# A change to a kernel

A Trainium2 kernel in raw Bass. Each change is traced through the code before it is run; then its result is given, and at the end why.

## The inputs

From the reference program:

~~~python
D_MODEL = 1024
BATCH = 1
SEQ = 256
DEPTH = 1
D_PLE = 256
D_MIX = D_MODEL
S5_WIDTH = D_MIX // 2
S5_GROUP = 16
S5_GROUPS = S5_WIDTH // S5_GROUP
S5_STATE = 64
RWKV_WIDTH = D_MIX - S5_WIDTH
RWKV_HEAD = 64
RWKV_HEADS = RWKV_WIDTH // RWKV_HEAD
D_IN = S5_WIDTH + 3 * RWKV_WIDTH
DECAY_LORA = 64
ICLR_LORA = 64
GATE_LORA = 128
RWKV_GN_EPS = 64e-5
N_EXPERTS = 32
TOP_K = 4
D_FF = D_MODEL
SWIGLU_LIMIT = 7.0
SWIGLU_ALPHA = 1.702
MOE_BLOCK = 256
RMS_EPS = 1e-6
LAMBDA_RE_MAX = -1e-4
kernel_name = 'hybrid_s5_rwkv7_moe_ple_layer'
~~~

The reference program's inputs, by name, type and shape:

~~~text
x: float32 [1, 256, 1024]
p: float32 [1, 1, 256, 256]
norm_mix_g: float32 [1, 1024]
w_in: float32 [1, 1024, 2048]
s5_lam_re: float32 [1, 32, 64]
s5_lam_im: float32 [1, 32, 64]
s5_log_dt: float32 [1, 32]
s5_b_re: float32 [1, 32, 64, 16]
s5_b_im: float32 [1, 32, 64, 16]
s5_c_re: float32 [1, 32, 16, 64]
s5_c_im: float32 [1, 32, 16, 64]
s5_d: float32 [1, 512]
s5_w_glu: float32 [1, 512, 512]
rwkv_mu_rkv: float32 [1, 3, 512]
rwkv_mu_wag: float32 [1, 3, 1024]
rwkv_w0: float32 [1, 512]
rwkv_w1: float32 [1, 1024, 64]
rwkv_w2: float32 [1, 64, 512]
rwkv_a0: float32 [1, 512]
rwkv_a1: float32 [1, 1024, 64]
rwkv_a2: float32 [1, 64, 512]
rwkv_g1: float32 [1, 1024, 128]
rwkv_g2: float32 [1, 128, 512]
rwkv_k_k: float32 [1, 512]
rwkv_k_a: float32 [1, 512]
rwkv_r_k: float32 [1, 8, 64]
rwkv_ln_w: float32 [1, 512]
rwkv_ln_b: float32 [1, 512]
w_out: float32 [1, 1024, 1024]
norm_moe_g: float32 [1, 1024]
router_w: float32 [1, 1024, 32]
router_b: float32 [1, 32]
exp_w_gate: float32 [1, 32, 1024, 1024]
exp_b_gate: float32 [1, 32, 1024]
exp_w_up: float32 [1, 32, 1024, 1024]
exp_b_up: float32 [1, 32, 1024]
exp_w_down: float32 [1, 32, 1024, 1024]
exp_b_down: float32 [1, 32, 1024]
norm_ple_g: float32 [1, 1024]
ple_w_proj: float32 [1, 256, 1024]
ple_w_gate: float32 [1, 1024, 1024]
final_norm_g: float32 [1024]
~~~

## The kernel

This version passes the check below. Parts that the changes do not touch are left out, as marked.

~~~python
from contextlib import ExitStack
import numpy as np
import concourse.bass as bass
from concourse import mybir
P = 128
T = 256
D = 1024
KD = D // P
W = 512
FT = W // P
TT = T // P
CH = 64
# ... lines 13 to 15 left out
E = 32
# ... lines 17 to 48 left out
C_PICK = C_E32 + E
NCONST = C_PICK + E
# ... lines 51 to 57 left out
def constants():
# ... lines 59 to 74 left out
    c[:, C_E32:C_E32 + E] = np.arange(E)
    c[:, C_PICK:C_PICK + E] = (p[:, None] % E == np.arange(E)[None, :]) & (p[:, None] // E != 1)
    return c
def layer(nc, io):
    with ExitStack() as ctx:
        def sb(name, shape, dt=F32):
            return ctx.enter_context(nc.sbuf_tensor(name, shape, dt))
        def sem(name):
            return ctx.enter_context(nc.semaphore(name))
# ... lines 84 to 109 left out
        xT, sq, hT, dh = feat(31, 2), feat(33, 2), feat(35, 2), feat(33, 2)
# ... lines 111 to 139 left out
        KA, RB, RK = units(6), units(7), units(28)
        yT = feat(45)
        yc, ysq, yrs = feat(44), feat(38), feat(40)
        ys5 = feat(25)
        mix_s5, mix_rw = feat(24), feat(35)
        x_tok = un(31, 2).rearrange("p (t d) -> p t d", d=D)
        x2 = x_tok
        wout = [un(8 + 2 * c, 2).rearrange("p (k n) -> p k n", n=D) for c in range(4)]
        ring = [un(a, RUN).rearrange("p (k n) -> p k n", n=D) for a in RING]
        win = [un(2 * c, 2).rearrange("p (k n) -> p k n", n=T) for c in range(8)]
        pT = lora_hidden.rearrange("p (k t) -> p k t", k=2)
        wproj = un(29, 2).rearrange("p (k n) -> p k n", n=D)
        router = un(41)[:, 0:KD * E].rearrange("p (k e) -> p k e", k=KD)
        x2T = un(27, 2).rearrange("p (k t) -> p k t", k=KD)
        logits = [banks[6][:, 0:E], banks[7][:, 0:E]]
        ssq, inv = small[:, 0:TT], small[:, TT:2 * TT]
        rbias = bb[:, 0, 0:E]
        head_pair = head_ones[:, 0:P:CH]
        norms, rest_mu = u0[:, 0:4 * TT * 2], u0[:, 32:32 + 2 * FT].rearrange("p (m f) -> p m f", f=FT)
        xn, xres = (un(33), un(34)), (un(36), un(35))
        parts = un(24, 3).bitcast(BF16).rearrange("p (t q d) -> p t q d", t=TT, q=3)
        bias_rest, bias_parts = (un(34), un(46)), un(39).bitcast(BF16).rearrange("p (m d) -> p m d", m=2)
        bias_down = un(42)[:, 0:D // 2]
        def by_run(row):
            return row.rearrange("p (c k m) -> p c m k", k=GROUP, m=P)
# ... lines 165 to 171 stand in the diff
            "built", "padded", "taps_done", "taps_ready", "g_turned", "g_copied",
            "stacked", "ustack_ready", "mag_ready", "table_arg", "table_ready", "into_done", "phase_off",
            "phase_on", "s5_out_done", "s5_y", "s5_gelu", "glu_done", "glu_sig", "mix_s5_ready",
            "kk_ready", "kk_squared", "kk_summed", "decay_ready", "exp_ready", "scaled", "rk_ready",
            "rk_summed", "bonus_ready", "scores_done", "scores_copied", "turn_done", "turned", "y_turned",
            "w_done", "w_copied", "xy_done", "xy_ready", "mo_ready",
            "u0_done", "u0_ready", "u_done", "u_ready", "state_done", "state_ready", "y_done", "y_copied",
# ... lines 179 to 185 stand in the diff
        chunk_in = [sem(f"chunk_in{c}") for c in range(NSLOT)]
        def chain(eng, name):
            n = [0]
            def link(ins):
                n[0] += 1
                ins.then_inc(s[name], 1)
                eng.wait_ge(s[name], n[0])
            return link
        def mm(out, lhsT, rhs, start, stop):
            return nc.tensor.matmul(out, lhsT, rhs, start=start, stop=stop, skip_group_check=True)
        def pair(out, lhsT, rhs, start=True, stop=True):
            for h in range(2):
                a = slice(h * CH, (h + 1) * CH)
                last = mm(out[a], lhsT[a], rhs[a], start, stop)
            return last
        OUT_BANK = (2, 3, 0, 1)
        SCORE_BANK = (4, 6, 0, 4, 6)
        INTO_BANK = ((2, 3), (6, 7))
        LORA_BANK = (5, 2, 5)
        def turn_x2(t, half):
            for k in range(4 * half, 4 * half + 4):
                last = nc.tensor.transpose(banks[4 + half][:, (k % 4) * P:(k % 4 + 1) * P], x2[:, t, k * P:(k + 1) * P], ident)
            return last
        order = [4, 5, 0, 1, 2, 3, 6, 7]
        at_place = [order.index(q) + 1 for q in range(8)]
        expert_weights = [io["exp_w_gate"], io["exp_w_up"], io["exp_w_down"]]
        def chunk_src(c, e):
            w = expert_weights[c // (KD // RUN)]
            k = RUN * (c % (KD // RUN))
            g = k // GROUP * GROUP
            rows = w[bass.ds(e, 1), g * P:(g + GROUP) * P, :].rearrange("o (p k) n -> p o k n", k=GROUP)
            return rows[:, :, k - g:k - g + RUN, :].rearrange("p o k n -> p (o k n)")
        def slot(c):
            return un(RING[c], RUN)
        with nc.Block() as block:
# ... lines 221 to 227 stand in the diff
                    if n == 1:
                        sp.dma_start(lora1[:, :, :], io["lora1"].rearrange("(k p) n -> p k n", p=P)).then_inc(s["lora_in"], 16)
                        sp.dma_start(lora2[:, :], io["lora2"]).then_inc(s["lora_in"], 16)
                        sp.dma_start(con[:, :], io["consts"]).then_inc(s["consts_in"], 16)
                sp.dma_start(wglu[:, :, :], io["w_glu"].rearrange("(k p) n -> p k n", p=P)).then_inc(s["glu_in"], 16)
                sp.wait_ge(s["proj_done"], 8)
                wo = io["w_out"].rearrange("(c k p) n -> c p k n", p=P, k=2)
                sp.dma_start(wout[3][:, :, :], wo[3]).then_inc(wout_in, 16)
# ... lines 236 to 241 stand in the diff
                sp.wait_ge(s["scaled"], 3)
                for c in (0, 4, 5):
                    sp.dma_start(slot(c), chunk_src(c, 0)).then_inc(chunk_in[c], 16)
                sp.wait_ge(s["lora2_done"], 6)
                sp.dma_start(pT[:, :, :], io["pT"].rearrange("(k p) t -> p k t", p=P)).then_inc(p_in, 16)
# ... lines 247 to 261 stand in the diff
                sp.dma_start(x_tok[:, :, :], io["x"].rearrange("(t p) d -> p t d", p=P)).then_inc(s["x_in"], 16)
                for c in (1,):
# ... lines 264 to 269 stand in the diff
                pool.dma_start(cc[:, 1, :], io["s5_c_im"]).then_inc(s["s5_in"], 16)
                pool.wait_ge(s["proj_done"], at_place[0])
                nc.gpsimd.memset(EL, 1.0).then_inc(s["pool_set"], 1)
                pool.wait_ge(s["pool_set"], 1)
# ... lines 274 to 290 stand in the diff
                A = nc.scalar.activation
                def clear(a, n):
                    A(un(a, n), par[:, NPARAM:NPARAM + 1].to_broadcast([P, n * UNIT]), ACT.Copy, scale=0.0).then_inc(s["pads_clear"], 1)
                act.wait_ge(s["eps_ready"], 1)
                clear(45, 1)
                clear(16, 1)
# ... lines 297 to 304 stand in the diff
                act.wait_ge(s["s5_vector"], 2)
                A(s5p[:, 7, :], s5p[:, 5, :], ACT.Sin)
                A(s5p[:, 8, :], s5p[:, 5, :], ACT.Sin, scale=0.5).then_inc(s["s5_scalar"], 1)
                act.wait_ge(s["rms_summed"], 1)
                A(root, banks[7][:, 0:T], ACT.Sqrt, bias=par[:, NPARAM:NPARAM + 1], scale=1.0 / D).then_inc(s["rms_root"], 1)
                clear(17, 1)
                for a in (18, 20, 22):
                    clear(a, 2)
                def half(g):
                    return slice(g * CH, (g + 1) * CH), slice(g * 16, (g + 1) * 16)
                act.wait_ge(s["s5_in"], 64)
                act.wait_ge(s["pads_clear"], 1)
                for m in range(2):
                    for g in range(2):
                        a, o = half(g)
                        A(cpad[a, m, :, o], cc[a, m, :].rearrange("p (j c) -> p j c", c=16), ACT.Copy, scale=(1.0, -1.0)[m]).then_inc(s["cpad_ready"], 1)
                def copy_proj(n):
                    q = order[n]
                    act.wait_ge(s["proj_done"], n + 1)
                    src = banks[n % 2][:, :].rearrange("p (f t) -> p f t", t=T)
                    if q < 2:
                        dst = uP[:, 2 * q:2 * q + 2].rearrange("p f s k -> p f k s")
                        src = src.rearrange("p f (k s) -> p f k s", s=SUB)
                    else:
                        dst = raw["rkv"[(q - 2) // 2]][:, 2 * (q % 2):2 * (q % 2) + 2, :]
# ... lines 330 to 412 left out
                for j in range(4):
                    a = slice(32 * j, 32 * j + 32)
# ... lines 415 to 421 left out
                for lev in range(LEVELS):
# ... lines 423 to 425 left out
                    if 1 <= lev <= 3:
                        for b in range(2):
                            act.wait_ge(s["turn_done"], 2 * lev + b - 1)
                            A((Bs, Ks, Vs)[lev - 1][:, 8 * b:8 * b + 8, :], banks[b].rearrange("p (u t) -> p u t", t=CH), ACT.Copy).then_inc(s["turned"], 1)
                act.wait_ge(s["s5_y"], 4)
                A(ys5[:, :, :], ys5[:, :, :], ACT.Gelu_apprx_tanh).then_inc(s["s5_gelu"], 1)
                for c in range(NCH):
                    act.wait_ge(s["u0_done"], c + 1)
                    A(u0[:, :], banks[0][:, 0:FT * CH], ACT.Copy).then_inc(s["u0_ready"], 1)
                    if c == 3:
                        act.wait_ge(s["centred"], 1)
                        A(ysq[:, :, 0:P], yc[:, :, 0:P], ACT.Square).then_inc(s["y_squared"], 1)
                    act.wait_ge(s["u_done"], c + 1)
                    A(uu[:, :], banks[1][:, 0:FT * CH], ACT.Copy).then_inc(s["u_ready"], 1)
                    act.wait_ge(s["y_done"], c + 1)
                    if c == 0:
                        act.wait_ge(s["w_done"], 2 * LEVELS)
                    A(yT[:, :, c * CH:(c + 1) * CH], banks[5][:, 0:FT * CH].rearrange("p (f t) -> p f t", t=CH), ACT.Copy).then_inc(s["y_copied"], 1)
                    if c < 2:
                        b = c
                        act.wait_ge(s["glu_done"], b + 1)
                        act.wait_ge(s["s5_y"], 4)
                        A(mix_s5[:, 2 * b:2 * b + 2, :], banks[2 + b].rearrange("p (f t) -> p f t", t=T), ACT.Sigmoid).then_inc(s["glu_sig"], 1)
                for t in range(TT):
                    o = slice(t * P, (t + 1) * P)
                    if t:
                        act.wait_ge(s["centred"], 2)
                        A(ysq[:, :, o], yc[:, :, o], ACT.Square).then_inc(s["y_squared"], 1)
                    act.wait_ge(s["head_averaged"], 2 * t + 2)
                    A(yrs[:, :, o], banks[7].rearrange("p (f t) -> p f t", t=P), ACT.Sqrt,
                      bias=par[:, NPARAM + 1:NPARAM + 2], scale=1.0 / CH).then_inc(s["var_root"], 1)
# ... lines 457 to 463 stand in the diff
                        for k in range(KD):
                            act.wait_ge(s["x2_turned"], k // 4 + 1)
                            last = A(x2T[:, k, 0:P], banks[4 + k // 4][:, (k % 4) * P:(k % 4 + 1) * P], ACT.Copy, scale=prm("g_moe")[:, k:k + 1])
                        last.then_inc(s["x2T_ready"], 1)
            @block.vector
            def _(dve):
                link = chain(dve, "dve_chain")
                V = nc.vector
                tt, ts, stt = V.tensor_tensor, V.tensor_scalar, V.scalar_tensor_tensor
                def reduce_angle(dst, turns, arg):
                    link(ts(turns, arg, INV_2PI, ROUND, ALU.mult, ALU.add))
                    link(ts(turns, turns, -ROUND, None, ALU.add))
                    link(stt(dst, turns, -PI_A, arg, ALU.mult, ALU.add))
                    link(stt(dst, turns, -PI_B, dst, ALU.mult, ALU.add))
                V.memset(ones_early, 1.0)
                V.memset(par[:, NPARAM:NPARAM + 1], 1e-6)
                V.memset(par[:, NPARAM + 1:NPARAM + 2], 64e-5).then_inc(s["eps_ready"], 1)
                dve.wait_ge(s["params_in"], 16)
                for m, name in enumerate(("mu_k", "mu_v")):
                    last = ts(rest_mu[:, m, :], prm(name), -1.0, 1.0, ALU.mult, ALU.add)
                last.then_inc(s["eps_ready"], 1)
                lre, lim = s5p[:, 1, :], prm("lam_im")
                dve.wait_ge(s["params_in"], 16)
                link(ts(lre, prm("lam_re"), -1e-4, None, ALU.min))
                dve.wait_ge(s["s5_scalar"], 1)
                tt(s5p[:, 2, :], lre, s5p[:, 0, :], ALU.mult).then_inc(s["s5_vector"], 1)
                link(tt(s5p[:, 3, :], lim, s5p[:, 0, :], ALU.mult))
                reduce_angle(s5p[:, 5, :], s5p[:, 6, :], s5p[:, 3, :])
                ts(s5p[:, 5, :], s5p[:, 5, :], PI, -PI, ALU.min, ALU.max).then_inc(s["s5_vector"], 1)
                dve.wait_ge(s["s5_vector"], 2)
# ... lines 494 to 501 stand in the diff
                    tt(raw["k"][:, 2 * n:2 * n + 2, :], banks[n][:, :].rearrange("p (f t) -> p f t", t=T),
                       root[:, None, :].to_broadcast([P, 2, T]), ALU.mult).then_inc(s["proj_copied"], 1)
                dve.wait_ge(s["rms_root"], 1)
                link(V.reciprocal(root, root))
                dve.wait_ge(s["x_scaled"], KD)
                tt(hT[:, :, :], x_gain[:, :, :], root[:, None, :].to_broadcast([P, KD, T]), ALU.mult).then_inc(s["h_ready"], 1)
                dve.wait_ge(s["h_ready"], 1)
                tt(dh[:, :, 1:T], hT[:, :, 0:T - 1], hT[:, :, 1:T], ALU.subtract)
                link(ts(dh[:, :, 0:1], hT[:, :, 0:1], -1.0, None, ALU.mult))
                for n, (dst, mu) in enumerate(((xw, "mu_w"), (xa, "mu_a"), (xg, "mu_g"))):
                    if n:
                        copy_normed(n - 1)
                    for k in range(KD):
                        m = stt(dst[:, k, :], dh[:, k, :], prm(mu)[:, k:k + 1], hT[:, k, :], ALU.mult, ALU.add)
                    m.then_inc(s["mixed"], 1)
                dve.wait_ge(s["s5_scalar"], 3)
                sh2, cs, zre, den, ca, cb, cr, ci = (s5p[:, i, :] for i in (9, 10, 11, 12, 13, 14, 17, 18))
                pr, pi = power[:, 0], power[:, 1]
                lbr, lbi = pr[:, 1, :], pi[:, 1, :]
                V.memset(pr[:, 0, :], 1.0)
                V.memset(pi[:, 0, :], 0.0)
                tt(ca, lre, lre, ALU.mult)
                tt(cb, lim, lim, ALU.mult)
                link(tt(sh2, s5p[:, 8, :], s5p[:, 8, :], ALU.mult))
                link(tt(den, ca, cb, ALU.add))
# ... lines 527 to 536 left out
                link(tt(ci, cr, ci, ALU.subtract))
# ... lines 538 to 542 left out
                link(tt(pr[:, 2, :], ca, cb, ALU.subtract))
# ... lines 544 to 548 left out
                tt(pr[:, 3:5, :], pr[:, 3:5, :], coef[:, 0, 0:2, :], ALU.subtract)
# ... lines 550 to 555 left out
                tt(coef[:, 0], coef[:, 0], coef[:, 2], ALU.subtract)
                link(tt(coef[:, 1], coef[:, 1], coef[:, 3], ALU.add))
                def products(prod, wr, wi, x):
# ... lines 559 to 564 left out
                    link(tt(a, a, b, ALU.subtract))
# ... lines 566 to 568 left out
                dve.wait_ge(s["s5_in"], 64)
                products(gprod, coef[:, 0], coef[:, 1], bb)
                def phase_off(H):
                    o = slice(8 * H, 8 * H + 8)
# ... lines 573 to 575 left out
                    if H:
                        dve.wait_ge(s["phase_on"], H)
# ... lines 578 to 584 left out
                    tt(zs[1], zs[1], hs[H][1], ALU.subtract).then_inc(s["phase_off"], 1)
                def phase_on(H):
                    o = slice(8 * H, 8 * H + 8)
# ... lines 588 to 599 left out
                    tt(hs[H][0], zs[0], zs[1], ALU.subtract).then_inc(s["phase_on"], 1)
# ... lines 601 to 604 left out
                def token_shift(name, dst):
                    src = raw[name]
                    tt(tmp[:, :, 1:T], src[:, :, 0:T - 1], src[:, :, 1:T], ALU.subtract)
# ... lines 608 to 625 left out
                tt(lw, Lc, lw, ALU.subtract).then_inc(s["decay_ready"], 1)
# ... lines 627 to 636 left out
                dve.wait_ge(s["consts_in"], 16)
# ... lines 638 to 650 left out
                tt(bh, kb, Lc, ALU.mult).then_inc(s["scaled"], 1)
                dve.wait_ge(s["proj_done"], at_place[2])
                tt(kh, k2, Lc, ALU.mult).then_inc(s["scaled"], 1)
# ... lines 654 to 659 left out
                tt(rt, rr, EL, ALU.mult).then_inc(s["scaled"], 1)
                V.memset(state[:, :], 0.0)
                phase_off(0)
                phase_on(0)
# ... lines 664 to 672 left out
                for m, (dst, mask) in enumerate(((X, C_SU1), (Mx, None), (KA, C_SU), (RB, C_UI), (RK, C_UI))):
# ... lines 674 to 693 left out
                def value_and_bonus():
                    dve.wait_ge(s["proj_copied"], 8)
                    add_shifted(1, "v", vv).then_inc(s["scaled"], 1)
                    dve.wait_ge(s["scaled"], 4)
# ... lines 698 to 700 left out
                    m.then_inc(s["bonus_ready"], 1)
                for lev in range(LEVELS):
# ... lines 703 to 709 left out
                        tt(d, d, banks[6 + b].rearrange("p (u t) -> p u t", t=CH), ALU.add).then_inc(s["xy_ready"], 1)
                        if lev < LEVELS - 1:
                            dve.wait_ge(s["xy_ready"], 2 * lev + b + 1)
                            turn_x(b).then_inc(s["y_turned"], 1)
                    if lev == 0:
                        value_and_bonus()
                    if lev == 1:
                        phase_on(1)
                    if lev:
                        s5_y(lev - 1)
                def glu_gate(b):
                    dve.wait_ge(s["glu_sig"], b + 1)
                    tt(mix_s5[:, 2 * b:2 * b + 2, :], mix_s5[:, 2 * b:2 * b + 2, :], ys5[:, 2 * b:2 * b + 2, :], ALU.mult).then_inc(s["mix_s5_ready"], 1)
                def centre(t):
                    o = slice(t * P, (t + 1) * P)
                    dve.wait_ge(s["head_averaged"], 2 * t + 1)
                    stt(yc[:, :, o], banks[6].rearrange("p (f t) -> p f t", t=P), -1.0 / CH, yT[:, :, o], ALU.mult, ALU.add).then_inc(s["centred"], 1)
                def normalise(t):
                    o = slice(t * P, (t + 1) * P)
                    dve.wait_ge(s["centred"], t + 1)
                    dve.wait_ge(s["var_root"], t + 1)
                    link(V.reciprocal(yrs[:, :, o], yrs[:, :, o]))
                    link(tt(yc[:, :, o], yc[:, :, o], yrs[:, :, o], ALU.mult))
                    for i in range(FT):
                        m = ts(yc[:, i, o], yc[:, i, o], prm("ln_w")[:, i:i + 1], prm("ln_b")[:, i:i + 1], ALU.mult, ALU.add)
# ... lines 735 to 740 stand in the diff
                    link(tt(state[:, :], banks[4][:, 0:FT * CH], state[:, :], ALU.add))
                    tt(state[:, :].rearrange("p (f v) -> p f v", v=CH), state[:, :].rearrange("p (f v) -> p f v", v=CH),
# ... lines 743 to 748 stand in the diff
                normalise(1)
                dve.wait_ge(s["x_in"], 16)
                def residual(n):
                    o = slice((n % 2) * 512, (n % 2 + 1) * 512)
                    dve.wait_ge(s["out_done"], n + 1)
                    tt(x2[:, n // 2, o], x_tok[:, n // 2, o], banks[OUT_BANK[n]][:, :], ALU.add).then_inc(s["x2_ready"], 1)
                residual(0)
                residual(1)
                dve.wait_ge(s["x2_root"], 1)
                link(V.reciprocal(inv[:, 0:1], inv[:, 0:1]))
                link(ts(by_run(xn[0]), plain(x2[:, 0, :]), inv[:, 0:1], None, ALU.mult))
                residual(2)
                link(V.tensor_copy(parts[:, 0, 0, :], xn[0]))
                link(tt(xres[0], xn[0], parts[:, 0, 0, :], ALU.subtract))
                link(V.tensor_copy(parts[:, 0, 1, :], xres[0]))
                tt(xres[0], xres[0], parts[:, 0, 1, :], ALU.subtract)
                residual(3)
            @block.tensor
            def _(pe):
                pe.wait_ge(s["eps_ready"], 1)
                for _ in range(20):
                    mm(banks[0][:, 0:P], ones_early, ones_early, True, True)
                for k in range(KD):
                    pe.wait_ge(s["sq_ready"], k // 4 + 1)
                    last = mm(banks[7][:, 0:T], ones_early, sq[:, k, :], k == 0, k == KD - 1)
# ... lines 774 to 780 stand in the diff
                    for f in range(2):
                        for k in range(KD):
                            if n == 0 and f == 0:
                                pe.wait_ge(s["x_scaled"], k + 1)
                            last = mm(banks[n % 2][:, f * T:(f + 1) * T], win[q][:, k, f * P:(f + 1) * P], (hT if n > 1 else x_gain)[:, k, :], k == 0, k == KD - 1)
                    last.then_inc(s["proj_done"], 1)
                def kernel_taps():
                    pe.wait_ge(s["cpad_ready"], 4)
                    pe.wait_ge(s["padded"], 4)
                    pe.wait_ge(s["padded"], 12)
                    pe.wait_ge(s["consts_in"], 16)
                    pe.wait_ge(s["lora2_copied"], 4)
                    pe.wait_ge(s["lora_hidden_ready"], 2)
                    for g in range(FT):
                        for m in range(2):
                            for n, width in ((0, 32), (1, 96)):
                                for i in range(4):
                                    j, a, o = 4 * g + i, slice(32 * i, 32 * i + 32), P * g + 32 * n
                                    out = banks[7][a, o:o + width].rearrange("p (n c) -> p n c", c=32)
                                    rhs = opad[m][:, 0:SUB - 1, j, :] if n else cpad[:, m, j:j + 1, :]
                                    last = mm(out, gfirst[:, m, j, :], rhs, g == 0 and m == 0 and n == 0, m == 1)
                    last.then_inc(s["taps_done"], 1)
                def turn_g(m):
                    pe.wait_ge(s["padded"], 4)
                    pe.wait_ge(s["lora2_copied"], 6)
# ... lines 806 to 812 left out
                def stack_u():
                    pe.wait_ge(s["proj_copied"], at_place[1])
                    for b in range(2):
                        pe.wait_ge(s["g_copied"], 5 + b)
                        for j in range(8 * b, 8 * b + 8):
                            a = slice(32 * (j % 4), 32 * (j % 4) + 32)
# ... lines 819 to 832 left out
                def s5_out(g):
# ... lines 834 to 838 left out
                    pe.wait_ge(s["phase_on"], g // 2 + 1)
# ... lines 840 to 852 left out
                pe.wait_ge(s["lora_in"], 32)
# ... lines 854 to 864 left out
                def lora_second_wa():
                    pe.wait_ge(s["lora_hidden_ready"], 1)
                    for n in range(2):
                        for i in (2 * n, 2 * n + 1):
                            for m in range(2):
                                a = slice(m * CH, (m + 1) * CH)
# ... lines 871 to 888 left out
                pe.wait_ge(s["consts_in"], 16)
                pe.wait_ge(s["kk_squared"], 1)
                pe.wait_ge(s["lora2_copied"], 6)
                for n in range(4 * TT):
                    tok = slice(n // FT * P, (n // FT + 1) * P)
# ... lines 894 to 915 left out
                for m, (l, r, needs) in enumerate(((bh, at, 1), (at, bh, 1), (kh, at, 2), (bh, rt, 3), (kh, rt, 3))):
                    pe.wait_ge(s["scaled"], needs)
# ... lines 918 to 931 left out
                def turn(n):
                    if n == 0:
                        pe.wait_ge(s["bonus_ready"], 1)
                    pe.wait_ge(s["scaled"], 4)
                    for b in range(2):
                        if n:
                            pe.wait_ge(s["turned"], 2 * n - 2 + b + 1)
                        for u in range(8 * b, 8 * b + 8):
                            last = pair(banks[b][:, (u % 8) * CH:(u % 8 + 1) * CH], fm((bh, kh, vv)[n], u), con[:, C_ID2:C_ID2 + CH])
                        last.then_inc(s["turn_done"], 1)
# ... lines 942 to 965 left out
                pe.wait_ge(s["turned"], 6)
                pe.wait_ge(s["bonus_ready"], 1)
                def glu(f):
                    if f == 0:
                        pe.wait_ge(s["s5_gelu"], 1)
                        pe.wait_ge(s["glu_in"], 32)
# ... lines 972 to 985 left out
                def project_out(t, halves, ks, first, last_part):
                    for hf in halves:
                        for n, k in enumerate(ks):
                            src = mix_s5[:, k, t * P:(t + 1) * P] if k < FT else mix_rw[:, k - FT, t * P:(t + 1) * P]
                            last = mm(banks[OUT_BANK[2 * t + hf]][:, :], src, wout[k // 2][:, k % 2, hf * 512:(hf + 1) * 512],
                                      first and n == 0, last_part and n == len(ks) - 1)
                        if last_part:
                            last.then_inc(s["out_done"], 1)
                tiles = [slice(i * CH, (i + 1) * CH) for i in range(FT)]
                for c in range(NCH):
                    if c:
                        pe.wait_ge(s["u0_ready"], c)
                    for i, o in enumerate(tiles):
# ... lines 999 to 1001 left out
                    for i, o in enumerate(tiles):
# ... lines 1003 to 1005 left out
                    for i, o in enumerate(tiles):
# ... lines 1007 to 1010 left out
                    for i, o in enumerate(tiles):
                        pair(banks[5][:, o], state[:, o], fm(rt, c * FT + i), False, False)
                    pe.wait_ge(s["u0_ready"], c + 1)
                    for i, o in enumerate(tiles):
                        last = pair(banks[1][:, o], X[:, c * FT + i, :], u0[:, o])
                    last.then_inc(s["u_done"], 1)
                    if c < NCH - 1:
                        for i, o in enumerate(tiles):
                            pair(banks[4][:, o], Ks[:, c * FT + i, :], Vs[:, c * FT + i, :], i == 0, False)
                    if c < 2:
                        glu(2 * c + 1)
                    else:
                        if c == 2:
                            pe.wait_ge(wout_in, 64)
                            pe.wait_ge(s["glu_sig"], 2)
                            pe.wait_ge(s["mix_s5_ready"], 2)
                        project_out(0, (c - 2,), range(FT), True, False)
                    if c == NCH - 1:
                        variance(0)
                    pe.wait_ge(s["u_ready"], c + 1)
                    if c < NCH - 1:
                        for i, o in enumerate(tiles):
                            last = pair(banks[4][:, o], Bs[:, c * FT + i, :], uu[:, o], False, True)
                        last.then_inc(s["state_done"], 1)
                    for i, o in enumerate(tiles):
                        last = pair(banks[5][:, o], uu[:, o], RB[:, c * FT + i, :], False, True)
                    last.then_inc(s["y_done"], 1)
# ... lines 1038 to 1045 stand in the diff
                    if t:
                        pe.wait_ge(s["x2_ready"], 2)
                        for half in range(2):
                            turn_x2(0, half).then_inc(s["x2_turned"], 1)
                    project_out(t, (1,), range(FT, KD), False, True)
                pe.wait_ge(s["x2T_ready"], 1)
                for k in range(KD):
                    mm(logits[0], x2T[:, k, 0:P], router[:, k, :], k == 0, k == KD - 1)
        experts(nc, io, ctx, arena, con, par, banks, ring, slot, chunk_in, chunk_src, p_in, pT, wproj, router, x2T, logits, turn_x2, inv, xn, xres, parts, by_run, plain, x2, bias_parts, bias_down, rbias)
def experts(nc, io, ctx, arena, con, par, banks, ring, slot, chunk_in, chunk_src, p_in, pT, wproj, router, x2T, logits, turn_x2, inv, xn, xres, parts, by_run, plain, x2, bias_parts, bias_down, rbias):
    def sb(name, shape, dt=F32):
        return ctx.enter_context(nc.sbuf_tensor(name, shape, dt))
    def un(i, n=1):
        return arena[:, i * UNIT:(i + n) * UNIT]
    def prm(name):
        a, n = PARAMS[name]
        return par[:, a:a + n]
    ident = con[:, C_ID:C_ID + P]
    ones = con[:, C_ONES:C_ONES + P]
    tri = con[:, C_TRI:C_TRI + P]
    HF = D // 2
    y = un(40)[:, 0:HF]
    xg = un(40)[:, HF:2 * HF].rearrange("p (k s) -> p k s", k=KD)
    gt = un(41)[:, 0:HF]
    up = un(41)[:, HF:2 * HF]
# ... lines 1071 to 1085 left out
    hot = un(38)[:, 512:512 + TT * TOPK * E].rearrange("p (t j e) -> p t j e", t=TT, j=TOPK)
    hotg = un(38)[:, 768:768 + TT * TOPK * E].rearrange("p (t j e) -> p t j e", t=TT, j=TOPK)
# ... lines 1088 to 1092 left out
    def sem(name):
        return ctx.enter_context(nc.semaphore(name))
    s = {n: sem("m_" + n) for n in (
        "gates_ready", "gates_turned", "gatesT_ready", "parted", "rest_ready", "ple_done", "ple_copied", "turned", "h_ready", "logits_done", "top_ready", "exp_ready",
# ... lines 1097 to 1103 left out
    def chain(eng, name):
        n = links.setdefault(name, [0])
        def link(ins):
            n[0] += 1
            ins.then_inc(s[name], 1)
            eng.wait_ge(s[name], n[0])
        return link
    ple = un(27, 2).rearrange("p (n d) -> p n d", d=HF)
    EARLY = 3
    def ple_proj(n, bank):
        t, hf = n // 2, n % 2
        for k in range(2):
            last = mm(bank[:, :], pT[:, k, t * P:(t + 1) * P], wproj[:, k, hf * HF:(hf + 1) * HF], k == 0, k == 1)
        return last
    with nc.Block() as block:
# ... lines 1119 to 1124 left out
        def _(act):
            for k in range(KD):
                act.wait_ge(s["turned"], k // 4 + 1)
# ... lines 1128 to 1145 left out
        def _(dve):
            link = chain(dve, "dve")
# ... lines 1148 to 1151 left out
            for i, name in enumerate(("actT_ready", "gT_done")):
# ... lines 1153 to 1156 left out
            tt(xres[1], xn[1], parts[:, 1, 0, :], ALU.subtract).then_inc(s["rest_ready"], 1)
# ... lines 1158 to 1170 left out
            every = [P, TT, TOPK, E]
            link(tt(hot[:, :, :, :], con[:, C_E32:C_E32 + E][:, None, None, :].to_broadcast(every),
# ... lines 1173 to 1175 left out
            tt(xres[1], xres[1], parts[:, 1, 1, :], ALU.subtract).then_inc(s["rest_ready"], 1)
# ... lines 1177 to 1186 left out
            tt(rank[:, :, :], rank[:, :, :], banks[4][:, 0:TT * E].rearrange("p (t e) -> p t e", t=TT), ALU.add)
            link(V.tensor_reduce(cnt[:, 0:1], banks[4][:, TT * E:TT * E + E], AX.X, ALU.max))
# ... lines 1189 to 1191 left out
            ts(nquad[:, 0:1], cnt[:, 1:2], float(E // QUAD), float(E // QUAD), ALU.mult, ALU.add)
            ts(nbase[:, 0:1], cnt[:, 1:2], float(E * NC), float((E - QUAD) * NC), ALU.mult, ALU.add)
        @block.tensor
        def _(pe):
            for half in range(2):
                turn_x2(1, half).then_inc(s["turned"], 1)
# ... lines 1198 to 1214 left out
            rows = [slice(n * E, (n + 1) * E) for n in range(4)]
# ... lines 1216 to 1220 left out
            for n in range(4):
                mm(banks[n][:, :], gatesT[rows[n], :], bias_down[rows[n], :], True, False)
    def scatter():
        for t in range(TT):
            for hf in range(2):
                a = slice(hf * 64, hf * 64 + 64)
                last = mm(banks[2 * t + hf][:, :], gT[a, t, :], y[a, :], False, True)
        return last
    GATE, UP, GAT, YB = banks[4], banks[5], banks[6], banks[7]
    def count(eng):
        return eng.value_load(nquad[0:1, 0:1], min_val=E // QUAD, max_val=MAX_PASS * E // QUAD)
    fin = un(33, 2).rearrange("p (t d) -> p t d", d=D)
    t2 = {n: sem("t_" + n) for n in (
        "fg_in", "scattered", "x3_ready", "squared", "root", "inverse", "ple_done", "turned", "h_ready",
        "gate_done", "sig_ready", "x4_ready", "squared2", "root2", "out_ready", "out")}
    fg = un(12)
    with nc.Block() as block:
        @block.sync
        def _(sp):
            n_quad = count(sp)
            base = sp.value_load(nbase[0:1, 0:1], min_val=(E - QUAD) * NC, max_val=(MAX_PASS * E - QUAD) * NC)
# ... lines 1242 to 1245 left out
            with sp.Fori(1, n_quad) as q:
                for i in range(QUAD * NC):
                    if i == 0 or (NSLOT + i) % NC == 0:
                        e = sp.snap((QUAD * q + ((NSLOT + i) // NC - QUAD)) % E)
                    refill(QUAD * NC * q - QUAD * NC, i, e)
            for i in range(QUAD * NC - NSLOT):
                refill(base, i, E - QUAD + (NSLOT + i) // NC)
            wg = io["ple_w_gate"].rearrange("(c k p) n -> c p k n", p=P, k=RUN)
# ... lines 1254 to 1257 left out
            sp.dma_start(fg[:, :], io["final_g"].to_broadcast([P, D])).then_inc(t2["fg_in"], 16)
# ... lines 1259 to 1273 left out
        def _(dve):
# ... lines 1275 to 1287 left out
            def expert(n):
                e = dve.snap(n % E)
                e_next = dve.snap((n + 1) % E)
# ... lines 1291 to 1317 left out
        def _(pe):
# ... lines 1319 to 1328 left out
            def expert(q, n, place):
                pe.wait_ge(s["xg_ready"], n + 1)
                pe.wait_ge(s["actT_ready"], n + 1)
                for m, (bank, done) in enumerate(((GATE, "gate_done"), (UP, "up_done"))):
                    for k in range(KD):
# ... lines 1334 to 1337 left out
                        for hf in range(2):
                            last = mm(bank[hf * 64:hf * 64 + 64, :], xg[:, k, :], ring[c][:, k % RUN, hf * HF:(hf + 1) * HF], k == 0, False)
# ... lines 1340 to 1342 left out
                    for hf in range(2):
                        last = mm(bank[hf * 64:hf * 64 + 64, :], pick, bias_parts[:, m, hf * HF:(hf + 1) * HF], False, True)
# ... lines 1345 to 1360 left out
                for k in range(KD):
# ... lines 1362 to 1365 left out
                    for hf in range(2):
                        last = mm(YB[hf * 64:hf * 64 + 64, :], actT[:, k % 4, k // 4, :], ring[c][:, k % RUN, hf * HF:(hf + 1) * HF], k == 0, k == KD - 1)
# ... lines 1368 to 1378 left out
    with nc.Block() as block:
        @block.vector
        def _(dve):
            link = chain(dve, "dve")
            def finish(t):
# ... lines 1384 to 1387 left out
                for hf in range(2):
                    o = slice(hf * HF, (hf + 1) * HF)
# ... lines 1390 to 1392 left out
            for t in range(TT):
                for hf in range(2):
                    dve.wait_ge(t2["scattered"], 2 * t + hf + 1)
                    o = slice(hf * HF, (hf + 1) * HF)
                    tt(fin[:, t, o], x2[:, t, o], banks[2 * t + hf][:, :], ALU.add).then_inc(t2["x3_ready"], 1)
            for n in range(4):
                t, kh = n // 2, n % 2
                dve.wait_ge(t2["turned"], n + 1)
# ... lines 1401 to 1404 left out
            for n in range(4):
                t, hf = n // 2, n % 2
                o = slice(hf * HF, (hf + 1) * HF)
# ... lines 1408 to 1416 left out
        def _(act):
# ... lines 1418 to 1424 left out
            for n in range(4):
                t, hf = n // 2, n % 2
                o = slice(hf * HF, (hf + 1) * HF)
# ... lines 1428 to 1430 left out
                if hf:
# ... lines 1432 to 1440 left out
        def _(pe):
            for t in range(TT):
                for hf in range(2):
                    a = slice(hf * 64, hf * 64 + 64)
                    mm(banks[2 * t + hf][:, :], gT[a, t, :], y[a, :], False, True).then_inc(t2["scattered"], 1)
            n_quad = count(pe)
            def gate(n, chunks):
                t, hf = n // 2, n % 2
                for c in chunks:
                    pe.wait_ge(chunk_in[c], 16 * QUAD * NC // NSLOT * n_quad + 16)
                    for k in range(RUN * c, RUN * c + RUN):
                        last = mm(banks[n][:, :], hT2[:, t, k, :], ring[c][:, k % RUN, hf * HF:(hf + 1) * HF], k == 0, k == KD - 1)
                return last
            ple_proj(3, banks[7]).then_inc(t2["ple_done"], 1)
            for n in range(4):
# ... lines 1456 to 1459 left out
                last.then_inc(t2["turned"], 1)
# ... lines 1461 to 1466 left out
        def _(sp):
            o = io["out"].rearrange("(t p) d -> p t d", p=P)
            for n in range(4):
                t, hf = n // 2, n % 2
                sp.wait_ge(t2["out_ready"], n + 1)
                sp.dma_start(o[:, t, hf * HF:(hf + 1) * HF], fin[:, t, hf * HF:(hf + 1) * HF]).then_inc(t2["out"], 16)
# ... lines 1473 to 1477 left out
def lay_out(a):
# ... lines 1479 to 1482 left out
    o["xT"] = np.ascontiguousarray(x.T)
# ... lines 1484 to 1501 left out
    o["router_b"] = f["router_b"].reshape(1, E)
    for n in ("exp_w_gate", "exp_w_up", "exp_w_down", "exp_b_gate", "exp_b_up", "exp_b_down", "ple_w_proj", "ple_w_gate"):
# ... lines 1504 to 1506 left out
def kernel(**inputs):
# ... lines 1508 to 1510 left out
    arrays, io = {}, {}
    for name, a in lay_out(inputs).items():
        a = np.ascontiguousarray(a)
        arrays["in_" + name] = a
        io[name] = nc.dram_tensor("in_" + name, a.shape, mybir.dt.from_np(a.dtype), kind="ExternalInput").ap()
    io["out"] = nc.dram_tensor("out_0", (T, D), F32, kind="ExternalOutput").ap()
    layer(nc, io)
    got = run_bass_kernel_spmd(nc, [arrays], core_ids=[0])
    return got.results[0]["out_0"].reshape(1, T, D)
~~~

## The check

Each version is built for the chip and then run in the instruction-level simulator with its race detector on. The run must end, and the outputs must be finite and agree with the reference within bounds. A version can fail by a data race, a semaphore race, a deadlock, NaN or inf, wrong values, a read of memory that it has not written, or a refusal by the build. The simulator fills memory that was never written with NaN and refuses most reads of bytes that still belong to an earlier tile.

## Change 1, to the kernel above

~~~diff
--- before.py
+++ after.py
@@ -165,7 +165,7 @@
         def plain(row):
             return row.rearrange("p (c m k) -> p c m k", k=GROUP, m=P)
         s = {n: sem(n) for n in (
-            "params_in", "consts_in", "s5_in", "xT_in", "lora_in", "glu_in", "x_in",
+            "params_in", "consts_in", "s5_in", "lora_in", "glu_in", "x_in",
             "eps_ready", "sq_ready", "rms_summed", "rms_root", "kk_norm", "shift_rest", "pool_set", "var_root", "x_scaled", "h_ready", "mixed", "proj_done", "proj_copied",
             "lora1_done", "lora_hidden_ready", "lora2_done", "lora2_copied",
             "s5_scalar", "s5_vector", "pads_clear", "cpad_ready",
@@ -179,7 +179,8 @@
             "head_averaged", "centred", "y_squared", "mix_rw_ready",
             "out_done", "x2_turned", "x2T_ready", "x2_ready", "x2_root",
             "dve_chain", "act_chain", "bias_split")}
-        win_in = [sem("win_in_u0"), sem("win_in_u1")] + [x for n in "rkv" for x in [sem("win_in_" + n)] * 2]
+        xT_in = [sem("xT_in_low"), sem("xT_in_high")]
+        win_in = [sem("win_in_u0"), sem("win_in_u1")] + [sem("win_in_r")] * 2 + [sem("win_in_k0"), sem("win_in_k1")] + [sem("win_in_v")] * 2
         wout_in = sem("wout_in")
         p_in = sem("p_in")
         bias_in = sem("bias_in")
@@ -221,7 +222,8 @@
             @block.sync
             def _(sp):
                 sp.dma_start(par[:, 0:NPARAM], io["params"]).then_inc(s["params_in"], 16)
-                sp.dma_start(xT[:, :, :], io["xT"].rearrange("(k p) t -> p k t", p=P)).then_inc(s["xT_in"], 16)
+                for hf in range(2):
+                    sp.dma_start(xT[:, 4 * hf:4 * hf + 4, :], io["xT"].rearrange("(k p) t -> p k t", p=P)[:, 4 * hf:4 * hf + 4, :]).then_inc(xT_in[hf], 16)
                 w = io["w_in"].rearrange("(k p) n -> p k n", p=P)
                 for n, q in enumerate(order):
                     sp.dma_start(win[q][:, :, :], w[:, :, q * T:(q + 1) * T]).then_inc(win_in[q], 16)
@@ -236,6 +238,15 @@
                 sp.wait_ge(s["rk_summed"], 1)
                 sp.dma_start(router[:, :, :], io["router_w"].rearrange("(k p) e -> p k e", p=P)).then_inc(s["glu_in"], 16)
                 sp.dma_start(wout[0][:, :, :], wo[0]).then_inc(wout_in, 16)
+                sp.wait_ge(s["scaled"], 4)
+                sp.wait_ge(s["phase_on"], 2)
+                sp.wait_ge(s["turn_done"], 2)
+                for m, b in enumerate(("exp_b_gate", "exp_b_up")):
+                    for r in range(P // E):
+                        sp.dma_start(bias_rest[m][r * E:(r + 1) * E, :], io[b]).then_inc(bias_in, 16)
+                for r in range(4):
+                    hf = r % 2
+                    sp.dma_start(bias_down[r * E:(r + 1) * E, :], io["exp_b_down"][:, hf * 512:(hf + 1) * 512]).then_inc(bias_in, 16)
                 sp.wait_ge(s["s5_out_done"], 4)
                 for c in (1, 2):
                     sp.dma_start(wout[c][:, :, :], wo[c]).then_inc(wout_in, 16)
@@ -247,15 +258,6 @@
                 sp.dma_start(rbias, io["router_b"].to_broadcast([P, E])).then_inc(p_in, 16)
                 sp.wait_ge(s["glu_done"], 2)
                 sp.dma_start(wproj[:, :, :], io["ple_w_proj"].rearrange("(k p) n -> p k n", p=P)).then_inc(p_in, 16)
-                sp.wait_ge(s["scaled"], 4)
-                sp.wait_ge(s["phase_on"], 2)
-                sp.wait_ge(s["turn_done"], 2)
-                for m, b in enumerate(("exp_b_gate", "exp_b_up")):
-                    for r in range(P // E):
-                        sp.dma_start(bias_rest[m][r * E:(r + 1) * E, :], io[b]).then_inc(bias_in, 16)
-                for r in range(4):
-                    hf = r % 2
-                    sp.dma_start(bias_down[r * E:(r + 1) * E, :], io["exp_b_down"][:, hf * 512:(hf + 1) * 512]).then_inc(bias_in, 16)
                 sp.wait_ge(s["u0_done"], NCH)
                 sp.wait_ge(s["y_done"], NCH)
                 sp.wait_ge(s["state_done"], NCH - 1)
@@ -264,6 +266,7 @@
                     sp.dma_start(slot(c), chunk_src(c, 0)).then_inc(chunk_in[c], 16)
             @block.gpsimd
             def _(pool):
+                pool.wait_ge(win_in[order[0]], 16)
                 pool.dma_start(bb[:, 0, :], io["s5_b_re"]).then_inc(s["s5_in"], 16)
                 pool.dma_start(bb[:, 1, :], io["s5_b_im"]).then_inc(s["s5_in"], 16)
                 pool.dma_start(cc[:, 0, :], io["s5_c_re"]).then_inc(s["s5_in"], 16)
@@ -274,17 +277,6 @@
                 nc.gpsimd.memset(EL[:, :, 0::CH], 0.0).then_inc(s["pool_set"], 1)
                 pool.wait_ge(s["proj_done"], at_place[1])
                 nc.gpsimd.memset(un(2, 2), 0.0).then_inc(s["pool_set"], 1)
-                G = nc.gpsimd
-                link = chain(pool, "bias_split")
-                pool.wait_ge(bias_in, 192)
-                pool.wait_ge(s["turned"], 6)
-                pool.wait_ge(s["bonus_ready"], 1)
-                for m in range(2):
-                    link(G.tensor_copy(bias_parts[:, m, :], bias_rest[m]))
-                    for a in (64, 96):
-                        o = slice(a, P)
-                        link(G.tensor_tensor(bias_rest[m][o], bias_rest[m][o], bias_parts[o, m, :], ALU.subtract))
-                        link(G.tensor_copy(bias_parts[o, m, :], bias_rest[m][o]))
             @block.scalar
             def _(act):
                 link = chain(act, "act_chain")
@@ -297,8 +289,8 @@
                 act.wait_ge(s["params_in"], 16)
                 A(s5p[:, 0, :], prm("log_dt"), ACT.Exp).then_inc(s["s5_scalar"], 1)
                 act.wait_ge(s["s5_vector"], 1)
-                act.wait_ge(s["xT_in"], 16)
                 for b in range(2):
+                    act.wait_ge(xT_in[b], 16)
                     A(sq[:, 4 * b:4 * b + 4, :], xT[:, 4 * b:4 * b + 4, :], ACT.Square).then_inc(s["sq_ready"], 1)
                 A(s5p[:, 4, :], s5p[:, 2, :], ACT.Exp)
                 A(s5p[:, 15, :], s5p[:, 2, :], ACT.Exp, scale=float(SUB)).then_inc(s["s5_scalar"], 1)
@@ -457,7 +449,7 @@
                 for t in range(TT):
                     act.wait_ge(s["x2_ready"], 2 * t + 2)
                     if t:
-                        act.wait_ge(s["bias_split"], 10)
+                        act.wait_ge(s["bias_split"], 2)
                     link(A(xn[t], x2[:, t, :], ACT.Square, accum_out=ssq[:, t:t + 1]))
                     A(inv[:, t:t + 1], ssq[:, t:t + 1], ACT.Sqrt, bias=par[:, NPARAM:NPARAM + 1], scale=1.0 / D).then_inc(s["x2_root"], 1)
                     if t == 0:
@@ -494,8 +486,9 @@
                 link(ts(s5p[:, 3, :], s5p[:, 5, :], float(SUB), None, ALU.mult))
                 th4 = s5p[:, 16, :]
                 reduce_angle(th4, s5p[:, 6, :], s5p[:, 3, :])
-                dve.wait_ge(s["xT_in"], 16)
                 for k in range(KD):
+                    if k % 4 == 0:
+                        dve.wait_ge(xT_in[k // 4], 16)
                     ts(x_gain[:, k, :], xT[:, k, :], prm("g_mix")[:, k:k + 1], None, ALU.mult).then_inc(s["x_scaled"], 1)
                 def copy_normed(n):
                     dve.wait_ge(s["proj_done"], n + 1)
@@ -735,6 +728,16 @@
                     link(m)
                     link(tt(yc[:, :, o], yc[:, :, o], bonus[:, :, o], ALU.add))
                     tt(mix_rw[:, :, o], yc[:, :, o], lg[:, :, o], ALU.mult).then_inc(s["mix_rw_ready"], 1)
+                def split_biases(m):
+                    dve.wait_ge(bias_in, 192)
+                    link(V.tensor_copy(bias_parts[:, m, :], bias_rest[m]))
+                    for a in (64, 96):
+                        o = slice(a, P)
+                        link(tt(bias_rest[m][o], bias_rest[m][o], bias_parts[o, m, :], ALU.subtract))
+                        last = V.tensor_copy(bias_parts[o, m, :], bias_rest[m][o])
+                        if a == 64:
+                            link(last)
+                    last.then_inc(s["bias_split"], 1)
                 for c in range(NCH - 1):
                     dve.wait_ge(s["state_done"], c + 1)
                     dve.wait_ge(s["y_done"], c + 1)
@@ -743,6 +746,7 @@
                        chunk_decay[:, :, c:c + 1].to_broadcast([P, FT, CH]), ALU.mult).then_inc(s["state_ready"], 1)
                     if c < 2:
                         glu_gate(c)
+                        split_biases(c)
                 centre(0)
                 centre(1)
                 normalise(0)
@@ -774,7 +778,7 @@
                 last.then_inc(s["rms_summed"], 1)
                 def project(n):
                     q = order[n]
-                    pe.wait_ge(win_in[q], 16 if q < 2 else 32)
+                    pe.wait_ge(win_in[q], 32 if q in (2, 3, 6, 7) else 16)
                     if n >= 2:
                         pe.wait_ge(s["h_ready"], 1)
                         pe.wait_ge(s["proj_copied"], n - 1)
@@ -1038,8 +1042,9 @@
                     if c == NCH - 2:
                         mean(0)
                 mean(1)
+                project_out(1, (0,), range(FT), True, False)
                 variance(1)
-                project_out(1, (0, 1), range(FT), True, False)
+                project_out(1, (1,), range(FT), True, False)
                 for t in range(TT):
                     pe.wait_ge(s["mix_rw_ready"], t + 1)
                     project_out(t, (0,), range(FT, KD), False, True)
~~~

### Trace

1. Hunks in order.
   - Semaphore names: `xT_in` leaves the dictionary. A list `xT_in` of two is added, and `win_in` gives q=4 and q=5 their own semaphores.
   - SP: the `xT` load becomes two halves.
   - SP: the twelve bias loads (`bias_rest` at units 34 and 46, `bias_down` in unit 42) move ahead of the `s5_out_done` wait.
   - Pool: a wait on `win_in[order[0]]` precedes its loads, and the bias split is removed.
   - ACT: the `xT` waits go per half, and the `bias_split` wait drops from 10 to 2.
   - DVE: the `xT` wait goes per half, and `split_biases(m)` is added and called at c=0 and c=1.
   - PE: the `project` threshold changes, and `project_out(1, ...)` is divided around `variance(1)`.

2. Input halves. SP issues `xT[:, 4 * hf:4 * hf + 4, :]` with 16 on `xT_in[hf]`. ACT at b=0 waits for the low semaphore and squares features 0 to 3; at b=1 it waits for the high one and squares 4 to 7. DVE at k=0 waits for low, at k=4 for high, and k=7 reads the high half. Each semaphore receives exactly one DMA of 16, so a full value means that half has landed. The two halves together cover all eight features, so no later read meets unwritten bytes. Closed.

3. Weight semaphores. `order = [4, 5, 0, 1, 2, 3, 6, 7]`, and the new list reads u0, u1, r, r, k0, k1, v, v. `project(0)` has q=4 and waits 16 on k0. `project(1)` has q=5 and waits 16 on k1. At n=4, q=2 waits 32 on r, whose two loads sum to 32; the last, q=7, waits 32 on v. The expression `32 if q in (2, 3, 6, 7) else 16` matches every entry. No partial mix of two loads can satisfy a 16.

4. Pool's new wait. Could `pool.wait_ge(win_in[order[0]], 16)` close a cycle with the S5 loads? SP issues `win[4]` as the first trip of its loop, with no wait printed before it and nothing from Pool needed. The S5 loads then add 64 to `s5_in`, as before. They only start later.

5. Does the SP reorder deadlock? SP now needs `scaled` 4, `phase_on` 2 and `turn_done` 2 before loading `wout[1]`, `wout[2]`, expert chunks, `pT`, `wproj` and `x_tok`. `scaled` 4 comes from `value_and_bonus` at level 0, and `phase_on` 2 from `phase_on(1)` at level 1. `turn(0)` gives `turn_done` 2 after `bonus_ready`. The printed consumers of the later loads are further on: `wout_in` 64 at PE c=2, `x_in` after `normalise(1)`. `glu_in` 32 is met by `w_glu` and the router, both issued before the new waits. Moreover `s5_out` waits `phase_on` for `g // 2 + 1`, so the following `s5_out_done` 4 already needed `phase_on` 2. No cycle appears.

6. DVE waits for `bias_in` 192 at c=0. Eight gate and up loads plus four down loads give 12 × 16 = 192. In the old position the loads sat behind `glu_done` 2. The second `glu_done` rests on c=1 work, for which PE needs DVE's progress, so a DVE wait at c=0 would have been in danger. The loads now precede that wait, so c=0 can always be met.

7. Are units 34, 46 and 42 free when the loads go out earlier? The three explicit waits travel with the loads, but the implied `s5_out_done` 4 and `glu_done` 2 are lost. Of printed aliases, `sq` and `dh` cover 33 and 34. They are read by PE (`sq`) and by DVE (`dh`), long before DVE reaches `scaled` 4. `xn[1]` is unit 34 but is written after `bias_split`. Printed chunk-time buffers sit at, among others, 6, 7, 24, 25, 28, 35, 38, 40, 44 and 45. `bonus` work after `scaled` 4 is covered, since `turn(0)` waits `bonus_ready` 1. The definitions of the level temporaries and S5 states stand in lines 84 to 139, left out; no printed line puts a live buffer there. The old list named `phase_on` 2 even though `s5_out_done` 4 already implied it, so it reads as a list made for these buffers, but that does not settle the unseen aliases.

8. Destination `bias_parts`, unit 39. Pool formerly waited `turned` 6 and `bonus_ready` 1 before writing it. DVE now arrives after `state_done` c+1. PE executes `pe.wait_ge(s["turned"], 6)` and `pe.wait_ge(s["bonus_ready"], 1)` before the chunk loop, so the first `state_done` follows both. The ordering survives through PE.

9. `split_biases` by hand, m=0. The fp32 `bias_rest[0]` [P, 1024] is copied to bf16 and linked. At a=64 the subtraction on partitions 64 to 127 is linked, then the copy is linked. At a=96 the subtraction on 96 to 127 is linked, then the copy adds 1 to `bias_split`. The Trainium skill's Vector engine page warns that the drain does not make a same-engine read after write safe; every dependent pair here has a chain wait between. Both SBUF inputs of each subtraction start in the same quadrant, 64 or 96, so the page's hang condition for differing start quadrants is not entered. The fp32 and bf16 operands lie in SBUF.

10. Count for ACT. m=0 and m=1 add one each, so `bias_split` reaches 2, matching the new wait. Only then does ACT write `xn[1]`, unit 34, whose last bias reader was in m=0. Every link in m=0 was waited on by DVE, and m=0's final copy is one of the two increments. The old 10 counted five linked instructions per m. The PE use of `bias_parts` lies in `experts`, in later blocks.

11. Does DVE stall others? At c=0, `state_ready` is signalled before `glu_gate(0)` and `split_biases(0)`, so PE and ACT go on. `dve_chain` counts grow, but `link` keeps its own running number. c=2 makes no call; m stays in 0 and 1.

12. PE reorder. `project_out(1, (0,), range(FT), True, False)` writes `OUT_BANK[2]`, bank 0, with start on k=0. Bank 0's last use is u0 of c=3, which ACT copies before `u0_ready` 4, and PE waited for that inside c=3. The hf=1 call writes bank 1, whose copy raised `u_ready` 4, also waited for. Operands: `mix_s5_ready` 2 and `wout_in` 64 were waited for at c=2, and k=0 to 3 uses `wout[0]` and `wout[1]`. The skill's PSUM page warns that a second `first_mm` in a bank clears the earlier group's bits; `variance` feeds bank 7, as ACT's read of `banks[7]` shows, so it opens no group in bank 0. The final halves use start False on the same banks.

13. `variance(1)` now comes later than `mean(1)` by one projection. It waits on ACT's squares, which depend on `centre(1)` and so on `mean(1)`, already issued. The `head_averaged` order 1, 2, 3, 4 is unchanged.

14. Weighing. No printed line gives a race, a short count or a cycle. The riskiest new access is the early DMA into units 34, 46 and 42, closed by the moved waits `scaled` 4, `phase_on` 2 and `turn_done` 2 as far as printed aliases go. A hidden level buffer there would make a data race, the main residual. The forecast is a pass.

Verdict before the run: it passes the check (chance of passing: 75 in 100).

### Result

The version passed the check. It also gave the right result on a Trainium2 chip.

## Why change 1 passed

A near version failed with a semaphore race:

~~~text
SemaphoreRace: Pool (I-107) waits for semaphore $191 win_in_k >= 16, which can be met by SP (I-55) (incremented it to 16) and also by SP (I-56) (incremented it to 32): on hardware the wait may pass after either.
~~~

From that version to this one:

~~~diff
--- before.py
+++ after.py
@@ -181,5 +181,5 @@
             "dve_chain", "act_chain", "bias_split")}
         xT_in = [sem("xT_in_low"), sem("xT_in_high")]
-        win_in = [sem("win_in_u0"), sem("win_in_u1")] + [x for n in "rkv" for x in [sem("win_in_" + n)] * 2]
+        win_in = [sem("win_in_u0"), sem("win_in_u1")] + [sem("win_in_r")] * 2 + [sem("win_in_k0"), sem("win_in_k1")] + [sem("win_in_v")] * 2
         wout_in = sem("wout_in")
         p_in = sem("p_in")
@@ -779,5 +779,5 @@
                 def project(n):
                     q = order[n]
-                    pe.wait_ge(win_in[q], 16 if q < 2 else 32)
+                    pe.wait_ge(win_in[q], 32 if q in (2, 3, 6, 7) else 16)
                     if n >= 2:
                         pe.wait_ge(s["h_ready"], 1)
~~~

The easiest place to break was the new `pool.wait_ge(win_in[order[0]], 16)`. `order[0]` is 4, the first half of the k weights. In the near version q=4 and q=5 shared `win_in_k`, and SP's I-55 and I-56 each added 16. The message names those two, raising it to 16 and then 32, and says Pool I-107's wait for 16 could be met by either.

The Trainium skill's DMA page gives the reason: a DMA's 16 is made up of per-engine completions. With two DMAs in flight on one semaphore, early counts of the second can fill a wait meant for the first.

The passing version has `[sem("win_in_k0"), sem("win_in_k1")]`, so `win_in[4]` receives one load of 16 and only that load can satisfy Pool's wait. The PE threshold changes with it: `32 if q in (2, 3, 6, 7) else 16`. The shared r and v semaphores are still waited for at their full 32, while u0, u1, k0 and k1 are waited for at 16. Leaving 32 on k0 or k1 would ask for a count that one load cannot give (not run).

Pool's wait only delays its S5 loads; Pool reads no weights after it.

The trace in hindsight. The forecast was right. Step 3 decided it: one load of 16 on k0, one on k1, and thresholds that match all eight entries. Step 4 tested Pool's wait only for a cycle and did not ask which increments could meet it; step 3's count answers that. Step 14 ranked the bias loads as riskiest, whereas the near run broke at Pool's wait.

Step 6's "a DVE wait at c=0 would have been in danger" is not borne out: `state_ready` is raised before `split_biases(c)`, as step 11 says. The old placement with this split is not run.

Step 7 rested on left-out buffer definitions. The simulator pass settles for the checker that no race is reported there; the chip run showed a right result.

To carry over. When a change adds a wait on an existing DMA semaphore, count every load that increments it: a wait for 16 needs a semaphore with one load, or one whose other loads' increments are ordered after the wait or after the increments it counts; otherwise the wait must ask for the full sum.
